# A change to a kernel

A Trainium2 kernel in raw Bass. Each change is traced through the code before it is run; then its result is given, and at the end why.

## The inputs

From the reference program:

~~~python
D_MODEL = 2048
BATCH = 1
SEQ = 512
DEPTH = 1
DEC_BATCH = 1
DEC_SEQ = 32
PAST_LEN = 512
CHUNK = 64
CONV_DIM = D_MODEL // 2
CONV_WIDTH = 31
GLA_HEADS = 4
GLA_DK = D_MODEL // 16
GLA_DV = D_MODEL // 8
GLA_RANK = 16
GLA_TAU = 16.0
QK_DIM = GLA_HEADS * GLA_DK
V_DIM = GLA_HEADS * GLA_DV
IN_COLS = 2 * CONV_DIM + 2 * QK_DIM + 2 * V_DIM + GLA_RANK
PEER_HEADS = 8
PEER_NKEYS = 128
PEER_TOPK = 16
PEER_DKEY = 256
PEER_BLOCK = 128
N_EXPERTS = PEER_NKEYS * PEER_NKEYS
LN_EPS = 1e-5
ALPHA = (2.0 * DEPTH) ** 0.25
BETA = (8.0 * DEPTH) ** -0.25
kernel_name = 'hymba_conformer_gla_peer_stream'
_drawn_inputs = setup_inputs
def setup_inputs(seed: int = 0) -> dict:
    key = jax.random.key(seed)
    ks = jax.random.split(key, 24)
    nrm = lambda i, shape, s: jax.random.normal(ks[i], shape, jnp.float32) * s
    dsc = D_MODEL ** -0.5
    w_in = jnp.concatenate([
        nrm(0, (DEPTH, D_MODEL, CONV_DIM), dsc * BETA),
        nrm(1, (DEPTH, D_MODEL, CONV_DIM), dsc),
        nrm(2, (DEPTH, D_MODEL, 2 * QK_DIM), dsc),
        nrm(3, (DEPTH, D_MODEL, V_DIM), dsc * BETA),
        nrm(4, (DEPTH, D_MODEL, V_DIM + GLA_RANK), dsc),
    ], axis=-1)
    return {
        'x_prompt': nrm(5, (BATCH, SEQ, D_MODEL), 1.0),
        'x_sample': nrm(6, (DEC_BATCH, DEC_SEQ, D_MODEL), 1.0),
        'state_conv': nrm(7, (DEPTH, DEC_BATCH, CONV_WIDTH - 1, CONV_DIM), 0.5),
        'state_gla': nrm(8, (DEPTH, DEC_BATCH, GLA_HEADS, GLA_DK, GLA_DV), 0.5),
        'w_in': w_in,
        'conv_w': nrm(9, (DEPTH, CONV_WIDTH, CONV_DIM), CONV_WIDTH ** -0.5),
        'conv_b': nrm(10, (DEPTH, CONV_DIM), 0.02),
        'conv_ln_g': 1.0 + nrm(11, (DEPTH, CONV_DIM), 0.02),
        'conv_ln_b': nrm(12, (DEPTH, CONV_DIM), 0.02),
        'gla_gate_w': nrm(13, (DEPTH, GLA_RANK, QK_DIM), GLA_RANK ** -0.5),
        'gla_gate_b': 1.0 + nrm(14, (DEPTH, QK_DIM), 0.1),
        'gla_norm_g': 1.0 + nrm(15, (DEPTH, V_DIM), 0.02),
        'w_out': nrm(16, (DEPTH, D_MODEL, D_MODEL), dsc * BETA),
        'ln1_g': 1.0 + nrm(17, (DEPTH, D_MODEL), 0.02),
        'ln1_b': nrm(18, (DEPTH, D_MODEL), 0.02),
        'peer_w_query': nrm(19, (DEPTH, D_MODEL, PEER_HEADS * PEER_DKEY), dsc),
        'peer_sub_keys': nrm(20, (DEPTH, PEER_HEADS, 2, PEER_NKEYS, PEER_DKEY // 2), (PEER_DKEY // 2) ** -0.5),
        'peer_u': nrm(21, (DEPTH, N_EXPERTS, D_MODEL), dsc),
        'peer_v': nrm(22, (DEPTH, N_EXPERTS, D_MODEL), BETA),
        'ln2_g': 1.0 + nrm(23, (DEPTH, D_MODEL), 0.02),
        'ln2_b': jax.random.normal(jax.random.fold_in(key, 99), (DEPTH, D_MODEL), jnp.float32) * 0.02,
    }
def setup_inputs(seed=0):
    import zlib
    import numpy as np
    out = dict(_drawn_inputs(seed))
    spreads = {}
    factors = {'conv_ln_g': 3.089,
     'conv_ln_b': 3.152,
     'gla_norm_g': 3.164,
     'ln2_g': 2.882,
     'ln2_b': 2.846}
    for name, (base, spread) in spreads.items():
        noise = np.random.default_rng([zlib.crc32(name.encode()), seed]).standard_normal(out[name].shape)
        drawn = base * np.exp(spread * noise) if base else spread * noise
        out[name] = __import__('jax').numpy.asarray(drawn.astype(out[name].dtype))
    for name, factor in factors.items():
        out[name] = (out[name] * factor).astype(out[name].dtype)
    return out
~~~

## The kernel

This version passes the check below. Parts that the changes do not touch are left out, as marked.

~~~python
from contextlib import ExitStack
import numpy as np
import concourse.bass as bass
from concourse import mybir
from concourse.alu_op_type import AluOpType as ALU
F32 = mybir.dt.float32
F32R = mybir.dt.float32r
BF16 = mybir.dt.bfloat16
U32 = mybir.dt.uint32
I32 = mybir.dt.int32
ACT = mybir.ActivationFunctionType
AX = mybir.AxisListType.X
P = 128
TP, TS = 512, 32
T = TP + TS
TH = T // 2
D = 2048
KT = D // P
CONV, CW = 1024, 31
CT = CONV // P
NPAD = CW - 1
EXT = NPAD + TP + NPAD + TS
YL = EXT - NPAD
HEADS, DK, DV, RANK = 4, 128, 256, 16
TAU = 16.0
CH = 64
NC = TP // CH
# ... lines 28 to 64 left out
class Counts:
    def __init__(self, eng):
        self.eng, self.base, self.loops = eng, {}, []
    def value(self, sem):
# ... lines 69 to 76 left out
    def done(self, ins, sem):
        self.inc(ins, sem)
        self.eng.wait_ge(sem, self.value(sem))
    def lag(self, ins, sem):
        self.inc(ins, sem)
        v = self.value(sem)
# ... lines 83 to 92 left out
        self.before = dict(self.c.base)
# ... lines 94 to 103 left out
def program(nc, xT, w_in, w_f, w_out, w_q, u_t, v_t, conv_state, conv_w, conv_vec, gla_state,
# ... lines 105 to 107 left out
    with ctx:
# ... lines 109 to 111 left out
        def sem(name):
            return ctx.enter_context(nc.semaphore(name))
# ... lines 114 to 120 left out
        xh = at("xh", [P, KT, T], F32R, X0)
        xl = at("xl", [P, KT, T], F32R, X1)
# ... lines 123 to 140 left out
        state = at("state", [P, NC + 1, DV], F32, M1)
        kdN = at("kdN", [CH, NC + 1, P], F32, M1 + 9216)
# ... lines 143 to 148 left out
        vN = at("vN", [CH, NC + 1, DV], F32, S0 + 6016)
        scT = at("scT", [CH, NC + 1, CH], F32, S0 + 15232)
        dist1 = at("dist1", [P, T], F32, S0 + 17536)
        s_new = at("s_new", [P, DV], F32, S0 + 19712)
        cwt = at("cwt", [P, CT, CW], F32, S0 + 20768)
        dist = [dist0, dist1]
        stmp = at("stmp", [CH, NC + 1, CH], F32, M1 + 9216)
        hf = at("hf", [P, CT, T], F32, M1 + CT * ROW)
        E0 = M0 + CT * ROW
        ext = at("ext", [P, 2, EXT], F32, E0)
# ... lines 159 to 161 left out
        cst = at("cst", [P, CT, NPAD], F32, E1)
        cpo = at("cpo", [P, 2, CT, NPAD], F32, E1 + CT * NPAD * 4)
        assert E1 + 3 * CT * NPAD * 4 <= M0 + 14 * ROW
# ... lines 165 to 220 left out
        assert M0 + 4 * ROW <= HG and HG + EG * ROWD <= M0 + 4 * ROW + 2 * HK * TH * 4
# ... lines 222 to 231 left out
        XT = HK * TH * 4
        t1h, t1l, t2h = [at(n, [P, HK, TH], F32R, M0 + 4 * ROW + j * XT) for j, n in enumerate(("t1h", "t1l", "t2h"))]
        t2l, t4h, t4l = [at(n, [P, HK, TH], F32R, M1 + j * XT) for j, n in enumerate(("t2l", "t4h", "t4l"))]
        xt_raw = at("xt_raw", [P, HK, TH], F32, M1 + 3 * XT)
        wraw2 = at("wraw2", [P, KT, P], F32, M1 + 3 * XT)
        assert 4 * ROW + 3 * XT == KT * ROW and 4 * XT == KT * ROW
        ps = ctx.enter_context(nc.psum_tensor("ps", [P, 8, 512], F32))
        x_in = [sem(f"x_in{i}") for i in range(4)]
        consts_in, wf_in, keys_in = sem("consts_in"), sem("wf_in"), sem("sub_keys_in")
        w_in_s = [sem("w_slot0_in"), sem("w_slot1_in")]
        whi, wlo = sem("w_hi_split"), sem("w_lo_split")
        mm = sem("tile_mm_done")
        x_hi, x_lo = sem("x_hi_split"), sem("x_lo_split")
        f_mm, f_out, z_out, ones_set = sem("f_mm"), sem("f_out"), sem("z_out"), sem("ones_set")
        dve, act = sem("dve_step"), sem("act_step")
        gz_mm, soft, gz_ra, gz_rd = sem("gate_mm"), sem("softplus"), sem("gate_read_act"), sem("gate_read_dve")
        vt_mm, vt_out, kt_mm, kt_out = sem("v_turned"), sem("v_out"), sem("k_turned"), sem("k_out")
        dist_s, decay_s, qke, sc_mm, sc_out = (
            sem("distances"), sem("decays"), sem("qk_decayed"), sem("score_mm"), sem("score_out"))
        qb_s, kd_s, p_mm, p_out, o_mm, o_out, rs_mm, head_out = (
# ... lines 252 to 257 stand in the diff
            sem("conv_square_used"), sem("conv_stored"),
            sem("conv_sums"), sem("conv_mean_mm"), sem("conv_stats_moved"), sem("conv_normed"),
            sem("conv_silu"), sem("mix_hi"), sem("head_mix_ready"),
            sem("conv_mix_ready"))
        tap_s, hf_st, hf_in = sem("conv_tap"), sem("head_stored"), sem("heads_back")
        yf_in = [sem("conv_back0"), sem("conv_back1")]
        r_s, rsq_s, rsq_u, rst_s, rmean_mm, x2n_s, x2a_s, x2h_s, x2_s, sc_set = (
            sem("residual_ready"), sem("residual_square"), sem("residual_square_used"), sem("norm1_sums"),
            sem("norm1_mean_mm"), sem("x2_normed"), sem("x2_scaled"), sem("x2_hi"), sem("x2_ready"),
            sem("score_pad_set"))
        inv_s, root_s = sem("inverse_variance"), sem("inverse_deviation")
        q_out, s_mm, s_out, topk_s, gd_s, ge_s, picks_s = (
            sem("q_out"), sem("key_scores"), sem("key_scores_out"), sem("head_picked"), sem("gate_diff"),
            sem("gate_exp"), sem("picks_ready"))
        zero_set, g_zero, g_ids, g_put, pk_s = (
            sem("zeros_set"), sem("g_cleared"), sem("g_indices"), sem("g_scattered"), sem("rest_packed"))
        h_st = [sem("h_stored0"), sem("h_stored1")]
# ... lines 275 to 306 left out
        NZ, NCV, NO, NQ = 6 * HEADS, 2 * CT, KT, 2 * PH
        A_OUT, A_Q, A_U = NZ + NCV, NZ + NCV + NO, NZ + NCV + NO + NQ
        BLK = 10
        assert BLK * HEADS == A_OUT and 2 * HEADS == CT
        A_V = A_U + KU
        D0 = A_V
        halves = [slice(h * TH, (h + 1) * TH) for h in range(2)]
        e_state, e_sample = NPAD + TP, NPAD + TP + NPAD
        LAST = HEADS - 1
        def n_conv(c):
            return A_OUT - 4 if c == CT - 1 else BLK * (c // 2) + 2 * (c % 2)
        def n_head(h, j):
            return BLK * h + 4 + j - (2 if h == LAST and j < 4 else 0)
        chunks = [(c, c * CH, CH) for c in range(NC)] + [(NC, TP, TS)]
        def parts(a):
            return a.rearrange("p (h t) -> p h t", h=2)
        def zr(u):
# ... lines 324 to 329 stand in the diff
        TURN = 2
        def f(ap):
            return ap.bitcast(F32)
        def raw(t, half):
            w = (wraw[:, 1], wraw[:, 0], wraw2[:])[t % 3]
            return w[:, half * HK:(half + 1) * HK]
        def op_part(w, q):
            return w[:, q // 2, (q % 2) * HK:(q % 2 + 1) * HK]
        def x_part(a, c, h):
            return a[:, c * HK:(c + 1) * HK, halves[h]]
        op_temp = ps[:, 6:8, :].rearrange("p b (k c) -> p (b k) c", c=P)
        def op_src(kind, i):
            return {1: lambda: raw(2 * i, 0), 2: lambda: raw(2 * i, 1), 3: lambda: raw(2 * i, 1),
                    4: lambda: raw(2 * i + 1, 1), 5: lambda: op_temp, 6: lambda: op_temp,
                    7: lambda: raw(2 * i + 1, 0)}[kind]()
        def bank(kind):
            return ps[:, {1: 4, 6: 4, 2: 1, 4: 2, 3: 2, 5: 3, 7: 5}[kind], 0:TH]
# ... lines 347 to 350 left out
        def _(sp):
            def load(dst, src, s):
                sp.dma_start(dst, src).then_inc(s, 16)
            def tile(src, u):
                load(wraw[:, u], src, w_in_s[u])
# ... lines 356 to 363 left out
            for dst, src in ((ident, ident_in), (iota, iota_in), (cvec, conv_vec), (gb, gate_b), (ng, norm_g),
                             (lvec, ln_vec), (masks, masks_in), (gw, gate_w), (cwt, conv_w)):
                load(dst[:], src, consts_in)
            def stream(src, n0, i0, i1):
                s = pairs(src)
# ... lines 369 to 372 left out
            i_last = BLK * LAST // 2
# ... lines 374 to 405 left out
            for t in range(2 * NP):
                if t < 2:
                    sp.wait_ge(wlo, A_U + KU - t)
                elif t == 2:
# ... lines 410 to 461 left out
            def v_group_in(g, last=False):
                for m in range(EG):
# ... lines 464 to 467 left out
                    elif m < 6:
                        h_pair(g + 1, m - 2)
                    elif not last:
# ... lines 471 to 482 left out
        def _(pool):
            nc.gpsimd.memset(ones[:], 1.0).then_inc(ones_set, 1)
            def lo(n, u, freed):
# ... lines 486 to 488 left out
                for k in range(0, KT, 4):
                    part = slice(k, k + 4)
                    ins = nc.gpsimd.tensor_tensor(wl[:, u, part], wraw[:, u, part], f(wh[:, u, part]), ALU.subtract)
# ... lines 492 to 506 left out
            for k in range(KT):
                pool.wait_ge(x2h_s, k + 1)
                nc.gpsimd.tensor_tensor(xl[:, k], x2t[k % NX][:], f(xh[:, k]), ALU.subtract).then_inc(x2_s, 1)
# ... lines 510 to 524 left out
            for b in range(NB):
                to, fr = slice(b * TS, (b + 1) * TS), slice(b * XSLOTS, (b + 1) * XSLOTS)
                for dst, src in ((x_ids, r_ids), (x_hid, r_hid), (x_gate, r_gate)):
                    nc.gpsimd.dma_start(dst[to], src[:, fr]).then_inc(pk_s, 16)
            pool.wait_ge(g_zero, 16 * 2 * NG)
            pool.wait_ge(pk_s, 16 * 3 * NB)
            def put(idx, gate):
                nc.gpsimd.indirect_dma_start(
                    g_elem, bass.IndirectOffsetOnAxis(ap=idx, axis=0), gate, None,
# ... lines 534 to 558 left out
        def _(pe):
            mat = nc.tensor.matmul
            def job(u, n, ah, al, out, waits, first_k=None, ks=range(KT), begin=True, end=True, split=None):
                if begin:
                    s, v = split or (wlo, n + 1)
                    pe.wait_ge(s, v)
                    for s, v in waits:
                        pe.wait_ge(s, v)
                for k in ks:
                    if first_k:
                        first_k(k)
                    for w, m in ((wh, ah), (wh, al), (wl, ah)):
                        for h in range(2):
                            ins = mat(out[:, h], w[:, u, k], m[:, k, halves[h]],
                                      start=(begin and k == ks[0] and w is wh and m is ah),
                                      stop=(end and k == ks[-1] and w is wl))
                if end:
                    ins.then_inc(mm, 1)
            pe.wait_ge(wf_in, 16)
            for k in range(KT):
                if k % 4 == 0:
                    pe.wait_ge(x_in[k // 4], 16)
                for h in range(2):
                    ins = mat(ps[0:RANK, 4 + h, 0:TH], wf_raw[:, k], x_raw[:, k, halves[h]],
                              start=(k == 0), stop=(k == KT - 1))
            ins.then_inc(f_mm, 1)
            def mean_mm(s1, s2, b, wait, value, done):
                pe.wait_ge(wait, value)
                for j, s in enumerate((s1, s2)):
                    for i in range(2):
                        ins = mat(ps[:, b + 2 * j + i, 0:TH], ones[:], s[:, halves[i]], start=True, stop=True)
                ins.then_inc(done, 1)
            def conv_waits(c, gate):
# ... lines 592 to 598 stand in the diff
                if h == LAST:
                    if i < 8:
                        head_job(h, 4 + i // 4, ks=range(4 * q, 4 * q + 4), begin=(q == 0), end=(q == 3))
                    return
# ... lines 603 to 616 stand in the diff
                    c, gate = CT - 1, j - 4
                    job(gate, n_conv(c) + gate, xh, xl, zr(gate), conv_waits(c, gate),
                        ks=range(8 * q, 8 * q + 8), begin=(q == 0), end=(q == 1))
                    return
                head_job(h, j, ks=range(8 * q, 8 * q + 8), begin=(q == 0), end=(q == 1))
            def gates(h):
                pe.wait_ge(f_out, 1)
                pe.wait_ge(consts_in, 16 * 9)
                if h:
                    pe.wait_ge(inv_s, h)
                for i in range(2):
                    ins = mat(ps[:, 4 + i, 0:TH], gw[:, h], flr[:, halves[i]], start=True, stop=True)
                ins.then_inc(gz_mm, 1)
            def gla(h):
                if h < LAST:
                    gates(h)
                    head_job(h, 1)
                vg_pieces(h, 0)
                for l in range(7):
# ... lines 636 to 644 left out
                    for c, t0, n in chunks:
                        if c == NC and l == 0:
                            continue
                        bank, col = (b, c * CH) if c < NC else (b + 1, 0)
# ... lines 649 to 652 left out
                pe.wait_ge(z_out, 6 * h + 4)
                pe.wait_ge(sc_out, 7 * h + 7)
                for c in range(NC):
                    for v in range(2):
                        col = (c % 2) * DV + v * P
# ... lines 658 to 660 left out
                conv_piece(h, 0)
                pe.wait_ge(vt_out, 2 * h + 1)
                for v in range(2):
                    ins = nc.tensor.transpose(ps[0:TS, 4, v * P:v * P + P], z[:, 2 + v, TP:T], ident[:])
                ins.then_inc(vt_mm, 1)
                conv_piece(h, 1)
                pe.wait_ge(kd_s, h + 1)
                pe.wait_ge(vt_out, 2 * h + 2)
                for c, t0, n in chunks:
                    ins = nc.tensor.transpose(ps[0:n, 4 + c // 4, (c % 4) * P:(c % 4) * P + P],
                                              ke[0][:, t0:t0 + n], ident[:])
                ins.then_inc(kt_mm, 1)
                conv_piece(h, 2)
                pe.wait_ge(kt_out, h + 1)
                for c in range(NC):
                    ins = mat(ps[:, 4 + c // 2, (c % 2) * DV:(c % 2 + 1) * DV], kdN[:, c], vN[:, c],
# ... lines 677 to 683 stand in the diff
                pe.wait_ge(p_out, 2 * h + 2)
                def o_ps(v, c, t0, n):
                    return ps[:, 4 + v, t0:t0 + n] if c < NC else ps[:, 6, v * TS:(v + 1) * TS]
                def o_scores(v):
                    for c, t0, n in chunks:
                        mat(o_ps(v, c, t0, n), vN[0:n, c, v * P:(v + 1) * P], scT[0:n, c, 0:n],
                            start=(c == 0 or (c == NC and v == 0)), stop=False)
                def o_states(v):
                    for c, t0, n in chunks[1:]:
                        ins = mat(o_ps(v, c, t0, n), state[:, c % NC, v * P:(v + 1) * P], qe[1][:, t0:t0 + n],
                                  start=False, stop=(c == NC - 1 or (c == NC and v == 1)))
                    return ins
                o_scores(0)
                conv_piece(h, 5)
                o_scores(1)
                o_states(0)
                conv_piece(h, 6)
                ins = o_states(1)
                ins.then_inc(o_mm, 1)
                conv_piece(h, 7)
                pe.wait_ge(o_out, h + 1)
                for i in range(2):
                    for v in range(2):
                        ins = mat(ps[:, 4 + i, 0:TH], ones[:], ke[v][:, halves[i]], start=(v == 0), stop=(v == 1))
                ins.then_inc(rs_mm, 1)
                if h == LAST:
                    pe.wait_ge(z_out, NZ)
                    mean_mm(csum1, csum2, 0, cst_s, 1, cmean_mm)
                for i in range(8, 16):
                    if h + 1 == LAST and i == 12:
                        gates(LAST)
                    conv_piece(h, i)
            pe.wait_ge(x_lo, 4)
# ... lines 717 to 723 stand in the diff
                gla(h)
            def w_out_k(k):
                if k >= CT:
                    pe.wait_ge(mix_s, 1 + (k >= 12))
                else:
                    pe.wait_ge(mixc_s, k + 1)
            for u in range(2):
                job(u, A_OUT + u, mh, ml, zr(u), [(stat_s, 1)], w_out_k, ks=range(CT, KT), end=False)
            for k in range(CT - 4):
                for u in range(2):
                    job(u, A_OUT + u, mh, ml, zr(u), [], w_out_k, ks=range(k, k + 1), begin=False, end=False)
            for u in range(2):
                job(u, A_OUT + u, mh, ml, zr(u), [], w_out_k, ks=range(CT - 4, CT), begin=False)
            with pe.Fori(1, NO // 2) as i:
                for u in range(2):
                    job(u, i * 2 + (A_OUT + u), mh, ml, zr(u), [(r_s, i * 2 + (u - 1))])
# ... lines 740 to 742 left out
            def q_job(u, n):
                job(u, n + A_Q, xh, xl, zr(u), [(q_out, n - 1)])
# ... lines 745 to 753 left out
            for k in range(KT - 6):
                for u in range(2):
                    job(u, A_Q + u, xh, xl, zr(u), [(r_s, NO)], x2_k, ks=range(k, k + 1), begin=(k == 0), end=False)
            for u in range(2):
                job(u, A_Q + u, xh, xl, zr(u), [], x2_k, ks=range(KT - 6, KT), begin=False)
# ... lines 759 to 767 left out
            with pe.Fori(0, KU // 4) as i:
                for w in range(4):
                    n = i * 4 + w
                    job(w % 2, n + A_U, xh, xl, zr(w % 2), [(h_out, n + 1)])
# ... lines 772 to 781 left out
            def pair(i, first=False):
                n = [n_op(kind, 0) + 1 if first else i * 7 + j for j, kind in enumerate((1, 2, 4, 5, 6, 3, 7))]
                product(1, n[0], [] if first else [(blk_sum, i * 7 - 6)],
                        x_part(xh, 0, 0), x_part(xl, 0, 0), op_slot(1, 0))
                product(2, n[1], [(h_out, KU + 1)] if first else [(blk_sum, i * 7 - 5)],
                        x_part(xh, 1, 0), x_part(xl, 1, 0), op_slot(2, 0))
# ... lines 788 to 793 left out
                product(3, n[5], [] if first else [(blk_sum, i * 7)],
                        x_part(xh, 1, 1), x_part(xl, 1, 1), op_slot(3, 0))
                product(7, n[6], [(xt_lo, 4)] if first else [],
                        x_part(xh, 0, 1), x_part(xl, 0, 1), op_slot(7, 0))
# ... lines 798 to 863 left out
        def _(a):
            C = Counts(a)
            go = nc.scalar.activation
            def hi(n, u, freed):
# ... lines 868 to 870 left out
                go(wh[:, u], wraw[:, u], ACT.Copy).then_inc(whi, 1)
            a.sem_inc(h_out, 2)
            for i in range(4):
                a.wait_ge(x_in[i], 16)
                go(xh[:, 4 * i:4 * i + 4], x_raw[:, 4 * i:4 * i + 4], ACT.Copy).then_inc(x_hi, 1)
# ... lines 876 to 878 left out
            go(parts(flr[:]), ps[0:RANK, 4:6, 0:TH], ACT.Copy).then_inc(f_out, 1)
# ... lines 880 to 883 left out
            def root_to_psum(buf, n):
                a.wait_ge(inv_s, n + 1)
                go(yr(1), parts(buf[:]), ACT.Sqrt).then_inc(root_s, 1)
            def gla_state_in(h):
                a.dma_start(state[:, 0], gla_state[:, h]).then_inc(gs_in, 16)
# ... lines 889 to 891 left out
            def conv_value(c):
                n = n_conv(c)
                a.wait_ge(mm, n + 1)
                hi(n + 2, 0, None)
            def conv_gate(c):
                n, e = n_conv(c) + 1, c % 2
# ... lines 898 to 900 left out
                go(ext[:, e, NPAD:NPAD + TH], ps[:, 2, 0:TH], ACT.Sigmoid)
                go(ext[:, e, NPAD + TH:e_state], ps[:, 3, 0:TP - TH], ACT.Sigmoid)
                go(ext[:, e, e_sample:EXT], ps[:, 3, TP - TH:TH], ACT.Sigmoid).then_inc(sg_s, 1)
                hi(n + 2, 1, None)
            def conv_square(c):
                a.wait_ge(yf_s, c + 1)
                a.dma_start(yf_dram[c], yfb[:, c % 2]).then_inc(yf_st, 16)
                if c:
                    a.wait_ge(csq_u, c)
                go(csq[:], yfb[:, c % 2], ACT.Square).then_inc(csq_s, 1)
            for c in range(2):
                conv_value(c)
                conv_gate(c)
            def evict(h, j):
                n = n_head(h, j)
                a.wait_ge(mm, n + 1)
                if h:
# ... lines 918 to 924 stand in the diff
                a.wait_ge(dist_s, 7 * h + l + 1)
                n = TP if l == 0 else T
                go(dist[l % 2][:, 0:n], dist[l % 2][:, 0:n], ACT.Exp, scale=1.0 / TAU).then_inc(decay_s, 1)
            def gla(h):
                nxt = 2 * h + 2 if h + 1 < HEADS else None
                if h:
                    a.wait_ge(head_out, h)
                    a.dma_start(hf_dram[:, 2 * h - 2:2 * h], z[:, 2:4]).then_inc(hf_st, 16)
                evict(h, 0)
                a.wait_ge(gz_mm, h + 1)
                C.done(go(parts(qe[0][:]), yr(0), ACT.Abs, bias=gb[:, h:h + 1]), gz_ra)
                C.done(go(qe[0][:], qe[0][:], ACT.Exp, scale=-1.0), act)
# ... lines 937 to 945 stand in the diff
                decay(h, 4)
                evict(h, 3)
                decay(h, 5)
                a.wait_ge(sc_mm, 7 * h + 5)
                go(qe[0][:], bcum[:], ACT.Exp, scale=1.0 / TAU).then_inc(decay_s, 1)
                if nxt:
                    evict(h, 4)
                else:
                    conv_value(CT - 1)
                a.wait_ge(dist_s, 7 * h + 7)
                go(dist[0][:], dist[0][:], ACT.Exp, scale=1.0 / TAU).then_inc(decay_s, 1)
                if nxt:
                    evict(h, 5)
                else:
                    conv_gate(CT - 1)
                a.wait_ge(vt_mm, 2 * h + 1)
                go(vN[:, 0:NC].rearrange("p (b c) v -> p b (c v)", c=2), ps[0:CH, 4:8, :], ACT.Copy).then_inc(vt_out, 1)
                a.wait_ge(vt_mm, 2 * h + 2)
                go(vN[0:TS, NC], ps[0:TS, 4, 0:DV], ACT.Copy).then_inc(vt_out, 1)
                a.wait_ge(kt_mm, h + 1)
                go(kdN[:, 0:NC].rearrange("p (b c) v -> p b (c v)", c=4), ps[0:CH, 4:6, :], ACT.Copy)
                go(kdN[0:TS, NC], ps[0:TS, 6, 0:P], ACT.Copy).then_inc(kt_out, 1)
                if nxt:
                    conv_value(nxt)
                else:
                    evict(h, 4)
                a.wait_ge(p_out, 2 * h + 2)
                a.dma_start(gla_p[:, h], state[:, NC]).then_inc(st_out, 16)
# ... lines 974 to 981 left out
                for v in range(2):
                    go(z[:, 2 + v, 0:TP], ps[:, 4 + v, :], ACT.Copy)
                    go(ke[v][:, 0:TP], ps[:, 4 + v, :], ACT.Square)
                go(z[:, 2:4, TP:T], ps[:, 6, 0:2 * TS].rearrange("p (v t) -> p v t", v=2), ACT.Copy)
                for v in range(2):
                    ins = go(ke[v][:, TP:T], ps[:, 6, v * TS:(v + 1) * TS], ACT.Square)
                ins.then_inc(o_out, 1)
                if not nxt:
                    conv_square(CT - 1)
                    evict(h, 5)
# ... lines 992 to 995 left out
                    for i in range(2):
                        r = slice(i * CT // 2, (i + 1) * CT // 2)
# ... lines 998 to 1010 left out
            for i in range(2):
                if i:
                    root(sum2, HEADS)
                go(mh[:, CT + 4 * i:CT + 4 * i + 4], hf[:, 4 * i:4 * i + 4], ACT.Copy).then_inc(mixh_s, 1)
            for c in range(CT + 1):
                if c < CT:
                    a.wait_ge(ycn_s, c + 1)
                    go(yf[:, c], yf[:, c], ACT.Silu, scale=cvec[:, 1, c:c + 1],
                       bias=cvec[:, 2, c:c + 1]).then_inc(ysilu_s, 1)
                if c:
                    a.wait_ge(ysilu_s, c)
                    go(mh[:, c - 1], yf[:, c - 1], ACT.Copy).then_inc(mixh_s, 1)
# ... lines 1023 to 1035 left out
            for k in range(KT + 1):
# ... lines 1037 to 1040 left out
                if k:
                    a.wait_ge(x2a_s, k)
                    go(xh[:, k - 1], x2t[(k - 1) % NX][:], ACT.Copy).then_inc(x2h_s, 1)
            a.wait_ge(sc_set, 1)
            def q_evict(u, n, hi_next):
# ... lines 1046 to 1048 left out
                go(parts(qT[:, u]), zr(u), ACT.Copy).then_inc(q_out, 1)
                if hi_next:
                    hi(n + (A_Q + 2), u, None)
            def score_evict(n, slot, first=False):
# ... lines 1053 to 1055 left out
                go(sc[:, slot, 0:4].rearrange("p q k -> p (q k)"), ps[:, 4 + 2 * (slot % 2), :], ACT.Copy)
                go(sc[0:TS, slot, 4], ps[0:TS, 5 + 2 * (slot % 2), 0:P], ACT.Copy).then_inc(s_out, 1)
# ... lines 1058 to 1069 left out
            def u_tile(n, w, first):
# ... lines 1071 to 1073 left out
                C.done(go(parts(hb[:, w // 2, w % 2]), zr(w % 2), ACT.Gelu), h_out)
# ... lines 1075 to 1078 left out
            def x_sum_hi(to, n):
                a.wait_ge(xt_s, n)
                go(to, xt_raw[:], ACT.Copy).then_inc(xt_hi, 1)
            def op_round(kind, i):
# ... lines 1083 to 1092 left out
                go(op_part(wh, q), op_src(kind, i), ACT.Copy).then_inc(op_hi, 1)
# ... lines 1094 to 1120 left out
            x_sum_hi(x_part(xh, 0, 1), 4)
            for i in range(NP):
# ... lines 1123 to 1125 left out
                go(hblk(i, 0, 0), bank(1), ACT.Copy).then_inc(part_s, 1)
# ... lines 1127 to 1138 left out
            for e in range(EG):
                a.wait_ge(wp_s, e + 1)
                go(Wh[0][:, e], wt[e % 2][:], ACT.Copy).then_inc(wh_s, 1)
# ... lines 1142 to 1145 left out
            def w_round(g, v, es):
                for e in es:
                    a.wait_ge(wp_s, g * EG + (EG + e + 1))
                    go(Wh[v][:, e], wt[e % 2][:], ACT.Copy).then_inc(wh_s, 1)
# ... lines 1150 to 1183 left out
        def _(v_):
            C = Counts(v_)
            tt_, ts_, stt_, cp = (nc.vector.tensor_tensor, nc.vector.tensor_scalar,
# ... lines 1187 to 1193 left out
            for i in range(4):
                s = slice(4 * i, 4 * i + 4)
                v_.wait_ge(x_hi, i + 1)
                C.inc(tt_(xl[:, s], x_raw[:, s], f(xh[:, s]), ALU.subtract), x_lo)
# ... lines 1198 to 1200 left out
            nc.vector.memset(keep[:, 0:TP:CH], 0.0)
            nc.vector.memset(keep[:, TP:TP + 1], 0.0)
            C.done(nc.vector.memset(scT[:], 0.0), dve)
            v_.wait_ge(consts_in, 16 * 9)
            def blocks(ap, l):
                m = LEVELS[l]
                n = (TP if m == CH // 2 else T) // (2 * m)
                return ap[:, 0:n * 2 * m].rearrange("p (n two m) -> p n two m", two=2, m=m), n, m
            def gla(h):
                q, k, c1 = z[:, 0], z[:, 1], 2 * h + (h < LAST)
                if h == LAST:
                    conv_rows(c1)
                    conv_taps(c1, 0, 4)
                v_.wait_ge(gz_ra, h + 1)
                C.done(ts_(parts(bcum[:]), yr(0), gb[:, h:h + 1], 0.0, ALU.add, ALU.min), gz_rd)
                if h < LAST:
                    conv_add_square(c1 - 1)
                    conv_rows(c1)
                    conv_taps(c1, 0, 4)
# ... lines 1220 to 1228 left out
                def take_scores(l):
                    v_.wait_ge(sc_mm, 7 * h + l + 1)
                    b = 4 + 2 * (l % 2)
                    m8 = masks[:, l:l + 1].to_broadcast([CH, NC, CH])
                    src = ps[0:CH, b, :].rearrange("p (c t) -> p c t", c=NC)
                    if l == 0:
                        C.done(tt_(scT[:, 0:NC], src, m8, ALU.mult), sc_out)
                        return
                    tt_(stmp[:, 0:NC], src, m8, ALU.mult)
                    dst = scT if l == 1 else stmp
                    C.done(tt_(dst[0:TS, NC, 0:TS], ps[0:TS, b + 1, 0:TS], masks[0:TS, l, 0:TS], ALU.mult), sc_out)
                    ins = tt_(scT[:, 0:NC], scT[:, 0:NC], stmp[:, 0:NC], ALU.add)
                    if l > 1:
                        ins = tt_(scT[0:TS, NC, 0:TS], scT[0:TS, NC, 0:TS], stmp[0:TS, NC, 0:TS], ALU.add)
                    C.done(ins, dve)
                distances(0)
                conv_taps(c1, 4, 6)
# ... lines 1246 to 1252 stand in the diff
                    if l == 0:
                        v_.wait_ge(z_out, 6 * h + 2)
                    n = TP if l == 0 else T
                    tt_(qe[l % 2][:, 0:n], q[:, 0:n], dist[l % 2][:, 0:n], ALU.mult)
                    C.done(tt_(ke[l % 2][:, 0:n], k[:, 0:n], dist[l % 2][:, 0:n], ALU.mult), qke)
                end = bcum[:, 0:TP].rearrange("p (c t) -> p c t", c=NC)
                tt_(dist[0][:, 0:TP].rearrange("p (c t) -> p c t", c=NC),
# ... lines 1260 to 1285 stand in the diff
                                ps[:, 4 + c // 2, (c % 2) * DV:(c % 2 + 1) * DV], ALU.mult, ALU.add),
                           p_out if c == NC - 1 else dve)
                v_.wait_ge(gs_in, 16 * (h + 1))
                v_.wait_ge(p_mm, 2 * h + 2)
                C.done(stt_(s_new[:], state[:, 0], qe[0][:, T - 1:T], ps[:, 4, 0:DV], ALU.mult, ALU.add), p_out)
                conv_add_square(c1)
                if h == HEADS - 1:
                    conv_taps(CT - 1, 12, CW)
                    conv_end(CT - 1)
                    conv_add_square(CT - 1)
                    v_.sem_inc(cst_s, 1)
                else:
                    glu(c1 + 1)
                v_.wait_ge(rs_mm, h + 1)
                C.done(ts_(parts(qe[0][:]), yr(0), 1.0 / DV, EPS, ALU.mult, ALU.add), dve)
                C.done(nc.vector.reciprocal(qe[0][:], qe[0][:]), inv_s)
                if h == LAST:
                    v_.wait_ge(cmean_mm, 1)
                    variance(CONV, sum1, sum2, sq, zr)
                    v_.sem_inc(stat_s, 1)
                v_.wait_ge(root_s, C.base[inv_s.name])
                for v in range(2):
                    C.done(stt_(z[:, 2 + v], z[:, 2 + v], ng[:, 2 * h + v:2 * h + v + 1], qe[0][:],
                                ALU.mult, ALU.mult), dve)
                v_.wait_ge(z_out, 6 * h + 6)
                for v in range(2):
                    j = 2 * h + v
                    to = hf[:, j] if h == HEADS - 1 else z[:, 2 + v]
                    C.done(tt_(to, z[:, 2 + v], z[:, 4 + v], ALU.mult), head_out if v else dve)
            def glu(c):
# ... lines 1316 to 1326 stand in the diff
                cp(cpo[:, 0, c], ext[:, e, TP:TP + NPAD])
                C.done(cp(cpo[:, 1, c], ext[:, e, EXT - NPAD:EXT]), dve)
            def conv_taps(c, w0, w1):
                for w in range(w0, w1):
                    y_, rows, tap = yb[w % 2], ext[:, c % 2, w:w + YL], cwt[:, c, w:w + 1]
                    if w == 0:
                        ins = ts_(y_[:], rows, tap, cvec[:, 0, c:c + 1], ALU.mult, ALU.add)
                    elif w == 1:
                        ins = ts_(y_[:], rows, tap, None, ALU.mult)
                    else:
                        ins = stt_(y_[:], rows, tap, y_[:], ALU.mult, ALU.add)
                    C.lag(ins, tap_s)
            def conv_end(c):
                e = c % 2
                if c and c % 2 == 0:
                    v_.wait_ge(yf_st, 16 * c)
                v_.wait_ge(tap_s, C.value(tap_s))
                tt_(yfb[:, e, 0:TP], yb[0][:, 0:TP], yb[1][:, 0:TP], ALU.add)
                C.done(tt_(yfb[:, e, TP:T], yb[0][:, e_state:YL], yb[1][:, e_state:YL], ALU.add), yf_s)
# ... lines 1346 to 1349 left out
            def variance(n, s1, s2, t, sums):
                C.done(ts_(parts(s1[:]), sums(0), 1.0 / n, None, ALU.mult), dve)
                C.done(tt_(t[:], s1[:], s1[:], ALU.mult), dve)
                C.done(stt_(parts(s2[:]), sums(1), 1.0 / n, parts(t[:]), ALU.mult, ALU.subtract), dve)
# ... lines 1354 to 1359 left out
            for e in range(2):
                nc.vector.memset(ext[:, e, 0:NPAD], 0.0)
# ... lines 1362 to 1364 left out
            for h in range(HEADS):
                if h < LAST:
                    conv_rows(2 * h)
                    conv_taps(2 * h, 0, CW // 2)
                    glu(2 * h + 1)
                    conv_taps(2 * h, CW // 2, CW)
# ... lines 1371 to 1373 left out
            def mix_lo(i):
                r = slice(CT + 4 * i, CT + 4 * i + 4)
# ... lines 1376 to 1380 left out
            for c in range(0, CT, 2):
# ... lines 1382 to 1384 left out
                v_.wait_ge(dve, C.value(dve))
# ... lines 1386 to 1392 left out
            with C.loop(NO // 2, {dve: 4, r_s: 2, rsq_u: 2}) as i:
                for u in range(2):
                    n = bass.ds(i * 2 + u, 1)
                    v_.wait_ge(mm, i * 2 + (A_OUT + u + 1))
                    C.done(stt_(parts(one(r1[:, n])), parts(one(f(xh[:, n]))), ALPHA, zr(u), ALU.mult, ALU.add), dve)
                    C.done(stt_(one(r1[:, n]), one(f(xl[:, n])), ALPHA, one(r1[:, n]), ALU.mult, ALU.add), r_s)
# ... lines 1399 to 1404 left out
            norm_stats(D, sum1, sum2, tmp[0], yr)
            v_.wait_ge(g_zero, 16 * 2 * NG)
            for k0 in range(0, KT, 2):
                for k in (k0, k0 + 1):
# ... lines 1409 to 1411 left out
                    C.inc(stt_(parts(x2t[k % NX][:]), yr(0), -1.0 / D, parts(r1[:, k]), ALU.mult, ALU.add), dve)
                for k in (k0, k0 + 1):
                    v_.wait_ge(dve, C.value(dve) - (k == k0))
                    C.inc(tt_(parts(x2t[k % NX][:]), parts(x2t[k % NX][:]), yr(1), ALU.mult), x2n_s)
# ... lines 1416 to 1432 left out
            for h in range(PH):
# ... lines 1434 to 1436 left out
                C.done(cp(sif[:], si[:]), dve)
# ... lines 1438 to 1441 left out
                cp(picks[:, 0, :, h], bs[:])
                ts_(pab[:, 0], pos[:], 4, None, ALU.logical_shift_right)
                C.done(ts_(pab[:, 1], pos[:], 15, None, ALU.bitwise_and), dve)
                C.done(cp(pabf[:], pab[:]), dve)
# ... lines 1446 to 1453 left out
            C.done(cp(gsum[:], g2[:, :, 0]), dve)
# ... lines 1455 to 1469 left out
            x_sum((xb(xh, 0, 1), xb(xh, 0, 0)), ((xb(xl, 0, 1), ALU.add), (xb(xl, 0, 0), ALU.subtract)), 1)
            x_sum_lo(t1l[:], t1h[:], 1)
            x_sum((xb(xh, 1, 1), xt_raw[:]), ((xb(xl, 1, 1), ALU.add),), 2)
            x_sum_lo(t2l[:], t2h[:], 2)
            x_sum((xb(xh, 1, 0), xt_raw[:]), ((xb(xl, 1, 0), ALU.add),), 3)
            x_sum_lo(t4l[:], t4h[:], 3)
            x_sum((xb(xh, 1, 1), xb(xh, 0, 1)), ((xb(xl, 1, 1), ALU.add), (xb(xl, 0, 1), ALU.subtract)), 4)
# ... lines 1477 to 1484 left out
            cp(s_gate[:], sparse(0))
            C.done(stt_(s_w[:], sparse(1), float(P), sparse(2), ALU.mult, ALU.add), dve)
            cp(s_ids[:], s_w[:])
            C.done(ts_(s_h[:], s_w[:], float(SD), s_tok[:], ALU.mult, ALU.add), dve)
            C.done(ts_(s_h[:], s_h[:], float(TS), None, ALU.add), dve)
            C.done(cp(s_hid[:], s_h[:]), dve)
# ... lines 1491 to 1493 left out
            cp(r_ids[:], r_f[:])
            C.done(ts_(r_f[:], r_f[:], float(SD), s_tok[0:TS], ALU.mult, ALU.add), dve)
            C.done(cp(r_hid[:], r_f[:]), dve)
# ... lines 1497 to 1502 left out
            C.done(cp(g_idx[:], flat(1)), dve)
            C.done(ts_(g_idx[:], g_idx[:], EG - 1, None, ALU.bitwise_and), dve)
            C.done(cp(g_col[0][:], g_idx[:]), dve)
# ... lines 1506 to 1511 left out
            for tt in G_TILES:
                ins = cp(g_idx[:, tt], g_col[1][:, tt])
# ... lines 1514 to 1530 left out
            def block(kind, i, to, src):
# ... lines 1532 to 1534 left out
                C.done(tt_(hblk(i, *to), hblk(i, *src), bank(kind), ALU.add), blk_sum)
# ... lines 1536 to 1539 left out
            x_sum_lo(x_part(xl, 0, 1), x_part(xh, 0, 1), 4)
# ... lines 1541 to 1579 left out
            def add_y(n, d):
# ... lines 1581 to 1589 left out
                elif n < EG:
# ... lines 1591 to 1598 left out
            def slot(s):
                if s % HB == 0:
                    v_.wait_ge(sh_in[s // HB], 16 * HB)
                    if s < SLOTS:
                        b = slice(s, s + HB)
# ... lines 1604 to 1674 left out
            norm_stats(D, fsum1, fsum2, fsq[0], yr)
            for k in range(KT):
                if k not in POOL_K:
                    a_ = parts(acc[:, k])
                    C.done(stt_(a_, yr(0), -1.0 / D, a_, ALU.mult, ALU.add), dve)
                    C.inc(tt_(a_, a_, yr(1), ALU.mult), n2_dve)
# ... lines 1681 to 1689 left out
def kernel(x_prompt, x_sample, state_conv, state_gla, w_in, conv_w, conv_b, conv_ln_g, conv_ln_b,
# ... lines 1691 to 1695 left out
    QK, V = HEADS * DK, HEADS * DV
    o = np.cumsum([0, CONV, CONV, QK, QK, V, V])
    part = {n: _tiles(w_in[:, o[i]:o[i + 1]], P) for i, n in enumerate(["val", "gate", "q", "k", "v", "g"])}
    order = []
    for h in range(HEADS):
        for c in (2 * h, 2 * h + 1):
            order += [part["val"][c], part["gate"][c]]
        order += [part["q"][h], part["k"][h], part["v"][2 * h], part["v"][2 * h + 1],
                  part["g"][2 * h], part["g"][2 * h + 1]]
# ... lines 1705 to 1707 left out
    ins = {
# ... lines 1709 to 1715 left out
        "conv_state": np.ascontiguousarray(np.asarray(state_conv)[0, 0].T.reshape(CT, P, NPAD).transpose(1, 0, 2)),
        "conv_w": np.ascontiguousarray(np.asarray(conv_w)[0].T.reshape(CT, P, CW).transpose(1, 0, 2)),
# ... lines 1718 to 1729 left out
    outs = {"y": (P, KT, T), "conv_p": (P, CT, NPAD), "conv_s": (P, CT, NPAD),
            "gla_p": (P, HEADS, DV), "gla_s": (P, HEADS, DV)}
# ... lines 1732 to 1741 left out
    def rows(a):
        return np.ascontiguousarray(np.asarray(a).transpose(2, 1, 0).reshape(1, 1, NPAD, CONV))
    def states(a):
        return np.ascontiguousarray(np.asarray(a).transpose(1, 0, 2))[None, None]
    return (np.ascontiguousarray(y[None, :TP]), np.ascontiguousarray(y[None, TP:]),
            rows(r["out_conv_p"]), states(r["out_gla_p"]), rows(r["out_conv_s"]), states(r["out_gla_s"]))
~~~

## The check

Each version is built for the chip and then run in the instruction-level simulator with its race detector on. The run must end, and the outputs must be finite and agree with the reference within bounds. A version can fail by a data race, a semaphore race, a deadlock, NaN or inf, wrong values, a read of memory that it has not written, or a refusal by the build. The simulator fills memory that was never written with NaN and refuses most reads of bytes that still belong to an earlier tile.

## Change 1, to the kernel above

~~~diff
--- before.py
+++ after.py
@@ -252,6 +252,7 @@
             sem("q_from_start"), sem("k_to_end"), sem("kv_mm"), sem("states"), sem("o_mm"), sem("o_out"),
             sem("rms_mm"), sem("head_done"))
         gs_in, st_out = sem("gla_state_in"), sem("gla_state_out")
+        p_first = sem("first_state_moved")
         cst_in, cst_out = sem("conv_state_in"), sem("conv_state_out")
         sg_s, glu_s, yf_s, csq_s, csq_u, yf_st, cst_s, cmean_mm, stat_s, ycn_s, ysilu_s, mixh_s, mix_s, mixc_s = (
             sem("gate_sigmoid"), sem("glu_done"), sem("conv_done"), sem("conv_square"),
@@ -324,6 +325,10 @@
             return ps[:, 2 * u:2 * u + 2, 0:TH]
         def yr(u):
             return ps[:, 4 + 2 * u:6 + 2 * u, 0:TH]
+        def value_ps(c):
+            return yr(1) if c % 2 and c < CT - 1 else zr(0)
+        def q_ps(h):
+            return yr(1) if h == LAST else zr(0)
         def yd(u, d):
             return ps[:, 4 + 2 * u + d, 0:TD]
         KEEP = {0: 0, 1: 1, 2: 3}
@@ -592,7 +597,7 @@
                 if c == CT - 1:
                     return [(z_out, 6 * LAST + 3 + gate)]
                 if c % 2:
-                    return [(sg_s if gate else glu_s, c)]
+                    return [(sg_s, c)] if gate else []
                 return [(z_out, 3 * c if gate else 3 * c - 1)] if c else []
             def conv_piece(h, i):
                 c, gate, q = 2 * h + 2 + i // 8, i // 4 % 2, i % 4
@@ -603,14 +608,20 @@
                 if c == CT - 1:
                     head_job(LAST, gate, ks=range(4 * q, 4 * q + 4), begin=(q == 0), end=(q == 3))
                     return
-                job(gate, n_conv(c) + gate, xh, xl, zr(gate), conv_waits(c, gate),
+                job(gate, n_conv(c) + gate, xh, xl, zr(1) if gate else value_ps(c), conv_waits(c, gate),
                     ks=range(4 * q, 4 * q + 4), begin=(q == 0), end=(q == 3))
             def head_job(h, j, **part):
-                if h == LAST and j not in (2, 3):
-                    w = [((glu_s, sg_s)[j % 2], CT - 1 if j < 2 else CT)]
+                if j == 0:
+                    w = [] if h == LAST else [(glu_s, 2 * h + 1)]
+                elif j == 1:
+                    w = [(sg_s, CT - 1 if h == LAST else 2 * h + 2)]
+                elif h == LAST and j == 2:
+                    w = [(glu_s, CT - 1)]
+                elif h == LAST and j >= 4:
+                    w = [((glu_s, sg_s)[j % 2], CT)]
                 else:
-                    w = [(z_out, 6 * h + j - 1)] if j >= 2 else [((glu_s, sg_s)[j], 2 * h + 2)]
-                job(j % 2, n_head(h, j), xh, xl, zr(j % 2), w, **part)
+                    w = [(z_out, 6 * h + j - 1)]
+                job(j % 2, n_head(h, j), xh, xl, zr(j % 2) if j else q_ps(h), w, **part)
             def vg_pieces(h, i):
                 j, q = 2 + i // 2, i % 2
                 if h == LAST and j >= 4:
@@ -677,7 +688,7 @@
                               start=True, stop=True)
                 ins.then_inc(p_mm, 1)
                 conv_piece(h, 3)
-                pe.wait_ge(p_out, 2 * h + 1)
+                pe.wait_ge(p_first, h + 1)
                 mat(ps[:, 4, 0:DV], kdN[0:TS, NC], vN[0:TS, NC], start=True, stop=True).then_inc(p_mm, 1)
                 conv_piece(h, 4)
                 pe.wait_ge(qb_s, h + 1)
@@ -717,7 +728,7 @@
             pe.wait_ge(ones_set, 1)
             for c in range(2):
                 for gate in range(2):
-                    job(gate, n_conv(c) + gate, xh, xl, zr(gate), conv_waits(c, gate))
+                    job(gate, n_conv(c) + gate, xh, xl, zr(1) if gate else value_ps(c), conv_waits(c, gate))
             for h in range(HEADS):
                 if h < LAST:
                     head_job(h, 0)
@@ -918,7 +929,7 @@
                     a.wait_ge(head_out, h)
                 if h and j == 2:
                     a.wait_ge(hf_st, 16 * h)
-                go(parts(z[:, j]), zr(j % 2), ACT.Silu if j >= 4 else ACT.Copy,
+                go(parts(z[:, j]), zr(j % 2) if j else q_ps(h), ACT.Silu if j >= 4 else ACT.Copy,
                    scale=DK ** -0.5 if j == 0 else 1.0).then_inc(z_out, 1)
                 hi(n + 2, j % 2, n + 1)
             def decay(h, l):
@@ -937,9 +948,9 @@
                 go(qe[0][:], qe[0][:], ACT.Ln, bias=1.0).then_inc(soft, 1)
                 if nxt:
                     conv_square(2 * h)
+                evict(h, 1)
                 decay(h, 0)
                 decay(h, 1)
-                evict(h, 1)
                 decay(h, 2)
                 evict(h, 2)
                 decay(h, 3)
@@ -1246,7 +1257,8 @@
                 for l in range(6):
                     if l < 5:
                         distances(l + 1)
-                    conv_taps(c1, 6 + 2 * l, 8 + 2 * l)
+                    if l:
+                        conv_taps(c1, 4 + 2 * l, 6 + 2 * l)
                     v_.wait_ge(decay_s, 8 * h + l + 1)
                     if l >= 2:
                         take_scores(l - 2)
@@ -1260,26 +1272,27 @@
                     end[:, :, CH - 1:CH].to_broadcast([P, NC, CH]), end, ALU.subtract)
                 C.done(tt_(dist[0][:, TP:T], bcum[:, T - 1:T].to_broadcast([P, TS]), bcum[:, TP:T], ALU.subtract),
                        dist_s)
+                conv_taps(c1, 16, 18)
+                take_scores(4)
                 conv_taps(c1, 18, 20)
-                take_scores(4)
-                conv_taps(c1, 20, 22)
                 take_scores(5)
                 v_.wait_ge(decay_s, 8 * h + 7)
                 C.done(tt_(qe[1][:], q, qe[0][:], ALU.mult), qb_s)
-                conv_taps(c1, 22, 24)
+                conv_taps(c1, 20, 22)
                 take_scores(6)
                 v_.wait_ge(decay_s, 8 * h + 8)
                 C.done(tt_(ke[0][:], k, dist[0][:], ALU.mult), kd_s)
-                conv_taps(c1, 24, CW)
+                conv_taps(c1, 22, 27)
                 if h == LAST:
                     glu(CT - 1)
+                conv_taps(c1, 27, CW)
                 conv_end(c1)
                 if h == LAST:
                     conv_rows(CT - 1)
                     conv_taps(CT - 1, 0, 12)
                 v_.wait_ge(p_mm, 2 * h + 1)
                 v_.wait_ge(st_out, 32 * h)
-                C.done(cp(state[:, 1], ps[:, 4, 0:DV]), dve)
+                C.done(cp(state[:, 1], ps[:, 4, 0:DV]), p_first)
                 for c in range(1, NC):
                     e = c * CH + CH - 1
                     C.done(stt_(state[:, c + 1], state[:, c], qe[0][:, e:e + 1],
@@ -1316,11 +1329,12 @@
                 e = c % 2
                 v_.wait_ge(mm, n_conv(c) + 1)
                 v_.wait_ge(sg_s, c + 1)
-                for r, src in ((slice(NPAD, NPAD + TH), ps[:, 0, 0:TH]),
-                               (slice(NPAD + TH, e_state), ps[:, 1, 0:TP - TH])):
+                value = value_ps(c)
+                for r, src in ((slice(NPAD, NPAD + TH), value[:, 0]),
+                               (slice(NPAD + TH, e_state), value[:, 1, 0:TP - TH])):
                     tt_(ext[:, e, r], src, ext[:, e, r], ALU.mult)
                 r = slice(e_sample, EXT)
-                C.done(tt_(ext[:, e, r], ps[:, 1, TP - TH:TH], ext[:, e, r], ALU.mult), glu_s)
+                C.done(tt_(ext[:, e, r], value[:, 1, TP - TH:TH], ext[:, e, r], ALU.mult), glu_s)
             def conv_rows(c):
                 e = c % 2
                 C.done(cp(ext[:, e, e_state:e_sample], cst[:, c]), dve)
~~~

### Trace

**Step 1. Hunks.**
- New semaphore `p_first`.
- `value_ps(c)`: banks 6,7 (`yr(1)`) for c = 1, 3, 5, else banks 0,1. `q_ps(h)`: banks 6,7 for h = 3, else banks 0,1.
- `conv_waits`: odd value jobs lose `(glu_s, c)`.
- `conv_piece` and the opening loop write values to `value_ps(c)`.
- `head_job`: new waits; j = 0 writes `q_ps(h)`.
- PE waits `p_first >= h+1` in place of `p_out >= 2h+1` before the sample matmul into bank 4.
- `evict` reads `q_ps(h)` for j = 0; `evict(h, 1)` moves ahead of `decay(h, 0)`.
- DVE tap ranges shift by two; `glu(CT-1)` sits between taps 26 and 27.
- `cp(state[:, 1], ...)` increments `p_first` in place of `dve`.
- `glu` reads `value_ps(c)`.

**Step 2. The `p_first` wait, head 0.** PE's loop writes `ps[:, 4 + c // 2, (c % 2) * DV:(c % 2 + 1) * DV]` with DV = 256:
- c = 0: bank 4, columns 0:256; c = 1: bank 4, columns 256:512.
- c = 2, 3: bank 5; c = 6, 7: bank 7.

It then raises `p_mm` to 1. DVE waits `p_mm >= 1`, copies `ps[:, 4, 0:DV]`, and `C.done` raises `p_first` to 1 and waits on it. The next DVE instruction is `stt_` for c = 1, which reads `ps[:, 4, 256:512]` over 128 partitions and increments `dve` only.

PE runs `conv_piece(0, 3)`, waits `p_first >= 1`, and issues `mat(ps[:, 4, 0:DV], kdN[0:TS, NC], vN[0:TS, NC], start=True, stop=True)`. The output has 128 partitions, so all four quadrants of bank 4 are written.

Is that matmul ordered against the c = 1 read? The overwritten bytes, columns 0:256, were read by the copy, and `p_first` covers that. For the c = 1 `stt_`:
- After it: PE waits on neither `dve` nor `p_out` before the matmul. `conv_piece(0, 3)` has q = 3, so `begin` is false and the job carries no waits.
- Before it: DVE waits `p_mm >= 2h+2` only after the whole c loop.

Both instructions are released by the same increment of `p_first`. The old wait, `p_out >= 2h+1`, came from the c = 7 `stt_` and covered every read of banks 4 to 7.

The Trainium skill, page "PSUM — Partial Sum Buffer", states that a TensorE write and a VectorE read in one bank and quadrant at the same time raise a collision even on disjoint columns, and that guarding must go by bank and quadrant, not by address. This pair is unordered on bank 4 in every head, from h = 0 on.

**Step 3. Value job of c = 1 in banks 6,7.** In the opening loop, `n_conv(1)` = 2 and the job waits only `wlo >= 3`. The earlier printed PE writes are the `f_mm` group in banks 4,5 and the jobs of c = 0 in banks 0 to 3; banks 6,7 are untouched so far. `glu(1)` waits `mm >= 3` and `sg_s >= 2` before reading, so the bytes are written first.

Who writes bank 6 or 7 next? The score loop of `gla(0)`: banks 4,5 for even l and 6,7 for odd l, following `b = 4 + 2 * (l % 2)`. On DVE, `glu(1)` precedes `gla(0)`, and its `C.done` completes before any `qke` increment. The PE's waits in that loop (lines 636 to 644) are left out; a score matmul needs `qke`, which would order it.

**Step 4. Values of c = 3 and 5.** `conv_piece(h, i)` gives c = 2h+2+i//8. For h = 0, i = 8..11 is the value of c = 3; for h = 1, c = 5. The last use of bank 6 is the `o_ps` sample output, read by ACT, which then raises `o_out`. PE waits `o_out >= h+1` before i = 8. That increment sits on the last Square of bank 6, and ScalarE's queue is strict FIFO by the same PSUM page. Bank 7's reads end at the c = 7 `stt_`, covered by PE's `p_out >= 2h+2`.

`root_to_psum` also writes `yr(1)`. Its printed name has no printed call inside `gla`; the call sites are left out. DVE's head code waits on `root_s` and multiplies by `qe[0]` in SBUF, and `root(sum2, HEADS)` is a separate function, so no printed line puts that write beside the value.

The DVE read of bank 4,5 (`yr(0)` after `rs_mm`) is in different banks from the PE write to 6,7. `glu(3)` is `glu(2h+1)` at h = 1, ahead of `gla(1)`, as in step 3.

**Step 5. `head_job` waits for h < 3.** j = 0 writes banks 0,1. Their last content is now the value of c = 2h, read by `glu(2h)`, which makes `glu_s` = 2h+1: 1, 3, 5 for h = 0, 1, 2. The wait matches. j = 1 writes banks 2,3 after `sg_s >= 2h+2`, as before. j >= 2 keeps `z_out >= 6h+j-1`.

**Step 6. Last head.** At h = 2, i = 8..15, c = 7, so `head_job(3, 0)` writes banks 6,7 with no wait but `wlo`. It follows `o_out >= 3` and `p_out >= 6` on PE, as in step 4. `evict(3, 0)` reads it after `mm >= n_head(3,0)+1` = 33 and raises `z_out` to 19. Score level 1 overwrites banks 6,7; DVE's first `qke` of head 3 follows `z_out >= 20`, which closes this through the unprinted `qke` wait.

`head_job(3, 2)` writes banks 0,1, last holding the value of c = 6; `glu(6)` gives `glu_s` = 7 = CT-1. j = 3 waits `z_out >= 20`, the eviction of k from banks 2,3. The value of c = 7 waits `z_out >= 21`, the eviction of j = 2. j = 4, 5 wait `glu_s`, `sg_s >= 8`, unchanged.

**Step 7. `evict(h, 1)` moved up.** It waits `mm >= n_head(h,1)+1` and `head_out >= h`. PE issues `head_job(h, 1)` right after `gates(h)` and before the score loop, so it needs no `decay_s`. Its weights come from `hi` calls earlier in ACT's stream. Its `hi(n + 2, 1, n + 1)` refers to the job just finished. The order of `z_out` increments is unchanged, and no cycle appears.

**Step 8. Taps.** 0:4, 4:6, then l = 1..5 give 6:8 up to 14:16, then 16:18, 18:20, 20:22, 22:27, 27:31. All 31 taps run once, in order. For h = 3, c1 = 6 uses `ext[:, 0]` and `glu(7)` writes `ext[:, 1]`; they are disjoint.

**Step 9. The `dve` count.** `Counts` tracks each semaphore, so one fewer `dve` increment shifts DVE's own waits consistently. `p_first` rises once per head, to 1..4, and PE's waits match. `p_out` still reaches 2h+2.

**Step 10. Weighing.** The bank moves, taps and counts close. The one open fault is step 2: a PE write and a DVE read of bank 4 with no ordering on any schedule, first met in head 0. The bytes are disjoint, so values in the simulator could stay right if the detector worked by byte alone, but the check counts bank conflicts. The forecast is a data race.

Verdict before the run: it fails with a data race (chance of passing: 17 in 100).

### Result

The version failed with a data race.

~~~text
PsumBankConflict: PSUM bank conflict (core 0): PE WRITE(ps) and the earlier DVE READ(ps) both use PSUM bank 4, partitions 0-31, and nothing orders them: the earlier instruction is DVE instruction #150 and engine PE is only synchronized with DVE instructions through #149.
Prior Instruction I-14948 : DVE TensorScalarPtr wait:S[first_state_moved]>=1 out=[dt.float32@state_69_set+512:[[2304, 128], [1, 256]]] in=[dt.float32@state_69_set+256:[[2304, 128], [1, 256]], dt.float32@qe0_72_set+127:[[544, 128], [1, 1]], dt.float32@ps_set+2304:[[4096, 128], [1, 256]]] op0=AluOpType.mult reverse0=False op1=AluOpType.add reverse1=False apply_transpose=False is_tensor_scalar_addr=False is_scalar_tensor_tensor=True is_tensor_tensor_scan=False negate_second_output=False  update:S[dve_step]++1
Current Instruction I-4902 :  PE Matmult wait:S[first_state_moved]>=1 out=[dt.float32@ps_set+2048:[[4096, 128], [1, 256]]] in=[dt.float32@vN_79_set+2048:[[2304, 32], [1, 256]], dt.float32@kdN_70_set+1024:[[1152, 32], [1, 128]]] start_tensor_calc=True stop_tensor_calc=True tile_size=(32, 128) tile_position=(0, 0)  update:S[kv_mm]++1
~~~

## Trying a fix

Step 2 found this: DVE #150 is the c = 1 `stt_` (`ps_set+2304`), while PE, released by `first_state_moved`, is synchronized only through #149. `p_first` has to ride on the c = 1 instruction, the last read of bank 4; `p_out` would also hold back for banks 5 to 7.

~~~diff
--- before.py
+++ after.py
@@ -1293,10 +1293,10 @@
                 v_.wait_ge(p_mm, 2 * h + 1)
                 v_.wait_ge(st_out, 32 * h)
-                C.done(cp(state[:, 1], ps[:, 4, 0:DV]), p_first)
+                C.done(cp(state[:, 1], ps[:, 4, 0:DV]), dve)
                 for c in range(1, NC):
                     e = c * CH + CH - 1
                     C.done(stt_(state[:, c + 1], state[:, c], qe[0][:, e:e + 1],
                                 ps[:, 4 + c // 2, (c % 2) * DV:(c % 2 + 1) * DV], ALU.mult, ALU.add),
-                           p_out if c == NC - 1 else dve)
+                           p_out if c == NC - 1 else p_first if c == 1 else dve)
                 v_.wait_ge(gs_in, 16 * (h + 1))
                 v_.wait_ge(p_mm, 2 * h + 2)
~~~

The increment now comes after both DVE reads of bank 4, and the remaining reads of the loop lie in banks 5 to 7, so the sample matmul meets no reader. `p_first` still rises once per head, and the next rise follows a later `p_mm`, hence PE's wait. The remaining risk is a fault hidden behind this one: the values and the last query in banks 6,7 lean on unprinted `qke` waits and root calls. That risk is moderate to small. Chance of passing: 84 in 100.

The patched version passed the check.

The passing run confirms that raising `p_first` from the c = 1 `stt_` orders the sample matmul, and nothing else stops this check; it was not run on a chip. The patch cures the fault and keeps the early release ahead of banks 5 to 7, giving up only the overlap with the c = 1 step. "the last read of bank 4" holds within the chunk loop: the `s_new` `stt_` reads `ps[:, 4, 0:DV]` later, after `p_mm`.

## Why change 1 failed

The rule that decides the case is in the message and in the Trainium skill, page "PSUM — Partial Sum Buffer": two engines in one bank and quadrant must be ordered, even on disjoint columns. Before the change, `p_out` from the c = 7 `stt_` covered every read of the chunk loop. By that page a chip is harmed whenever the two accesses overlap in time, with a collision error and wrong read data (not run).

The trace in hindsight. The forecast was right, and step 2 decided it. The result settles step 10's doubt: between two engines in PSUM the detector works by bank and quadrant, not by byte alone. Steps 3 and 6 rested on the left-out `qke` waits of the score loop, and step 4 on left-out call sites of `root_to_psum`; the patched version keeps those bank moves unchanged and passes, so the simulator met no unordered access there.

To carry over. When a PE wait before a PSUM write is moved to an earlier increment, list every read and write by another engine in the same bank and quadrant, not only those of the overwritten columns, and check that each is still ordered against the PE write. For those that come first, PE needs, for each engine among them, an increment from that engine's last one or from something ordered after it.
